# A change to a kernel

A Trainium2 kernel in raw Bass. Each change is traced through the code before it is run; then its result is given, and at the end why.

## The inputs

From the reference program:

~~~python
D_MODEL = 1024
BATCH = 1
SEQ = 512
DEPTH = 2
MIX_WIDTH = D_MODEL
GDN_HEADS = 4
GDN_DK = D_MODEL // 8
GDN_DV = D_MODEL // 8
GDN_CONV = 4
GDN_CHUNK = 64
GDN_QK = GDN_HEADS * GDN_DK
GDN_V = GDN_HEADS * GDN_DV
SC_WIDTH = D_MODEL // 4
SC_CONV = 3
DIFF_HEADS = 4
DIFF_DV = D_MODEL // 16
DIFF_DQK = DIFF_DV // 2
DIFF_QK = DIFF_HEADS * 2 * DIFF_DQK
DIFF_V = DIFF_HEADS * DIFF_DV
ATTN_BLOCK = 128
REL_BUCKETS = 32
REL_MAX_DIST = 128
PEER_HEADS = 8
PEER_KEYS = 128
PEER_EXPERTS = PEER_KEYS * PEER_KEYS
PEER_TOPK = 16
PEER_DKEY = D_MODEL // 4
PEER_BLOCK = 128
EPS = 1e-6
IN_SPLITS = (GDN_QK, GDN_QK, GDN_V, GDN_V, GDN_HEADS, GDN_HEADS,
             SC_WIDTH, SC_WIDTH, SC_WIDTH,
             DIFF_QK, DIFF_QK, DIFF_V)
IN_WIDTH = 2 * GDN_QK + 2 * GDN_V + 2 * GDN_HEADS + 3 * SC_WIDTH + 2 * DIFF_QK + DIFF_V
kernel_name = 'hybrid_gdn_shortconv_diffattn_peer'
_drawn_inputs = setup_inputs
def setup_inputs(seed: int = 0) -> dict:
    key = jax.random.key(seed)
    ks = jax.random.split(key, 20)
    f32 = jnp.float32
    def nrm(k, shape, scale):
        return jax.random.normal(k, shape, f32) * scale
    dt = jnp.exp(jax.random.uniform(ks[6], (DEPTH, GDN_HEADS), f32, math.log(1e-3), math.log(1e-1)))
    return {
        'x': nrm(ks[0], (BATCH, SEQ, D_MODEL), 1.0),
        'rel_bias': nrm(ks[1], (REL_BUCKETS, DIFF_HEADS), 0.5),
        'attn_norm': 1.0 + nrm(ks[2], (DEPTH, D_MODEL), 0.02),
        'w_in': nrm(ks[3], (DEPTH, D_MODEL, IN_WIDTH), D_MODEL ** -0.5),
        'gdn_conv': nrm(ks[4], (DEPTH, GDN_CONV, 2 * GDN_QK + GDN_V), GDN_CONV ** -0.5),
        'gdn_a_log': jnp.log(jax.random.uniform(ks[5], (DEPTH, GDN_HEADS), f32, 1.0, 16.0)),
        'gdn_dt_bias': dt + jnp.log(-jnp.expm1(-dt)),
        'gdn_out_norm': 1.0 + nrm(ks[7], (DEPTH, GDN_DV), 0.02),
        'sc_conv': nrm(ks[8], (DEPTH, SC_CONV, SC_WIDTH), SC_CONV ** -0.5),
        'diff_q_norm': 1.0 + nrm(ks[9], (DEPTH, DIFF_DQK), 0.02),
        'diff_k_norm': 1.0 + nrm(ks[10], (DEPTH, DIFF_DQK), 0.02),
        'diff_lambda': nrm(ks[11], (DEPTH, 4, DIFF_DQK), 0.1),
        'diff_subln': 1.0 + nrm(ks[12], (DEPTH, DIFF_DV), 0.02),
        'w_out': nrm(ks[13], (DEPTH, MIX_WIDTH, D_MODEL), MIX_WIDTH ** -0.5),
        'ffn_norm': 1.0 + nrm(ks[14], (DEPTH, D_MODEL), 0.02),
        'peer_wq': nrm(ks[15], (DEPTH, D_MODEL, PEER_HEADS * PEER_DKEY), D_MODEL ** -0.5),
        'peer_keys': nrm(ks[16], (DEPTH, PEER_HEADS, 2, PEER_KEYS, PEER_DKEY // 2), (PEER_DKEY // 2) ** -0.5),
        'peer_u': nrm(ks[17], (DEPTH, PEER_EXPERTS, D_MODEL), D_MODEL ** -0.5),
        'peer_v': nrm(ks[18], (DEPTH, PEER_EXPERTS, D_MODEL), 0.25),
    }
def setup_inputs(seed=0):
    import zlib
    import numpy as np
    out = dict(_drawn_inputs(seed))
    spreads = {}
    factors = {'gdn_out_norm': 3.085, 'diff_q_norm': 3.234, 'diff_k_norm': 3.213, 'diff_subln': 3.407}
    for name, (base, spread) in spreads.items():
        noise = np.random.default_rng([zlib.crc32(name.encode()), seed]).standard_normal(out[name].shape)
        drawn = base * np.exp(spread * noise) if base else spread * noise
        out[name] = jnp.asarray(drawn.astype(out[name].dtype))
    for name, factor in factors.items():
        out[name] = (out[name] * factor).astype(out[name].dtype)
    return out
~~~

## The kernel

This version passes the check below. Parts that the changes do not touch are left out, as marked.

~~~python
import math
from contextlib import ExitStack
import concourse.bass as bass
import numpy as np
from concourse import mybir
P = 128
D = 1024
SEQ = 512
DEPTH = 2
TILES = SEQ // P
PAIRS = DEPTH * TILES
KC = D // P
EPS = 1e-6
GH = 4
# ... lines 15 to 30 left out
UNIT = 4
# ... lines 32 to 37 left out
PG, PA, P_CW, P_SW, P_ON, P_QG, P_SUB, P_NA, P_DT, P_LAM = 0, 1024, 1032, 1080, 1086, 1214, 1278, 1342, 1346, 1350
# ... lines 39 to 47 left out
WIDE = 2
PIECES = 8
PIECE = KC // PIECES * WIDE * 512
def blocks_of(g):
    return range(WIDE * g, WIDE * g + WIDE)
def banks_of(kind, g, who):
# ... lines 54 to 59 stand in the diff
    out += banks_of("pj", 0, front) + banks_of("pj", 1, front)
    out += [f"xT{i}.{t}" for i in range(3)]
# ... lines 62 to 70 stand in the diff
    out += [f"mT{i}.{k}" for k in tails for i in range(2)]
    for part in score_parts(t):
        for g in part:
            out += banks_of("wq", g, tails)
# ... lines 75 to 97 left out
def buffers():
    loads, arrives, last, count, turn = {}, {}, {}, {}, 0
    for i in range(PIECES * len(WEIGHTS)):
        layer, kept = WEIGHTS[i // PIECES][3][0] // TILES, False
        if i in HELD_AT:
            b = WSLOTS + HELD_AT[i]
            kept = last.get(b, -1) in HELD_AT and WEIGHTS[last[b] // PIECES][3][0] // TILES == layer
# ... lines 105 to 122 left out
def nth(name, k, i=1):
    return TIMES.get(name, 1) * k + i
SELECT = ""
PLAN = {
    0: 'sc:N r4:U r5:U r6:UU r7:U r8:UU r9:UUU r10:U r13:U r14:U r15:U r16:U r18:UU r19:U r20:U',
    1: 'n0:UUUUUUUUU n1:UUUU pj1:UU pj2:U pj3:UUUU xT:UUUUU pj4:R pj5:UUU pj6:UUUUUUU pj7:UU cN:UU kbT:UUUUUU X0:GCU L1:UU L2:UUV L3:UV L4:UVU L5:RUUU L6:UUUUU wT:UUUU vn:VUU sn:V y:UV at1:V at3:V pv3:UUUUU op1:UUUUUU wq0:UUUUUUUUUUUUUUUUU wq1:UU wq2:UUUU wq3:UUUU sc:UUGU r2:CV r3:V r4:V r5:V r6:VV r9:V r12:V r14:V r15:NVU r18:VV r19:V r20:VR',
    2: 'n0:UU n1:UUUUUUUUUUUUUU pj0:UUU pj1:UUVU pj2:UUUUUU pj3:UUUUVUUUUUUUUUUU xT:UUUUUUU pj5:UUUUUUUU pj6:UUUUU pj7:UUUUUU cN:UUVUV kbT:GVU X0:UV L1:UUV L2:UUUU L3:UV L4:UUV L5:UV L6:CUUUUS wT:UUV vn:UUUU sn:V y:VU at1:V at2:UV at3:V pv3:UUU op0:UUU op1:VUUURUUU nm:V wq0:UUUUUUUU wq1:UUUUUU wq2:UU wq3:UUU r2:N r3:V r4:VV r5:VVG r9:C r10:V r11:V r13:V r14:V r15:UUU r16:V r17:V r18:V r20:U turn:U',
    3: 'n0:UUVU pj3:UU xT:URV pj4:V pj6:U pj7:UU conv:VUU cN:UUV kbT:UUUUVUUUUU X0:UV L1:UVUUUUU L2:VUUUUUUU L3:U L4:UUUUUUUU L5:UUVUUUUU L6:UUUV wT:UVUUUUUUUU vn:SUGU sn:C y:UUUVV at1:V at2:UVVR at3:UUUU pv3:UUUVUU op0:UUU op1:UUUUUU wq0:UUUUUUU wq1:UU wq2:UUUUUUUU wq3:UUUUUUUUUUUUU sc:UUUUU r0:V r2:VVV r6:V r7:V r9:VVV r11:GV r13:C r15:V r17:V r19:VV r20:N turn:U',
    4: 'n0:UU n1:UUUUUUU pj0:UUUUUUUUUUUU pj1:UUUUUUUUUUU pj2:UUUUUUUUUUUUUUU pj3:UUU xT:UUU pj4:UUUUUUU pj5:UUUUUUUUU pj6:UUUUUUU pj7:GVUU conv:VU cN:VU kbT:VV X0:URV L1:UUU L2:V L3:V L4:V L5:VU L6:VUU wT:UCUUUVUUS vn:VUUUUU sn:UU y:UUVV at1:UV at2:V at3:UU pv3:U op0:UU op1:VV wq0:UUUUUUU wq1:U wq2:UU wq3:UUUU sc:URUUUU r1:V r3:NV r4:G r5:V r6:V r7:VVC r9:VV r12:VV r14:U r17:UUV r18:VUU r19:UUU r20:V r21:V turn:U',
    5: 'n0:V n1:U pj0:UUUUU pj2:UUUUU pj3:UUU xT:UV pj4:UUU pj5:U pj6:VUU pj7:U conv:RU cN:UUUVV kbT:VUUUU X0:UUUUV L1:UUU L2:VUUUU L3:UUVU L4:UUU L5:UU L6:UUUUVUV wT:GUUS vn:CUUUU sn:UV y:UUUUVUUV pv3:UUUUUUU op0:UUUUUUUUUUU op1:UUUVVU wq0:UUUUUUUUUUUUUUUUUU wq1:UUU wq2:UUUUU wq3:UUU sc:U r4:VV r6:V r9:VV r10:VV r12:GV r13:R r14:CV r16:V r17:V r18:VN r19:V r21:V turn:U',
    6: 'n0:V n1:UUUUUUUUUUU pj0:UUUUU pj1:RVU pj2:UUUUUUUU pj3:UUUUUU xT:UUUUUUUUU pj4:UUUU pj5:UUU pj6:UUUUUU pj7:UUUUUUUU cN:VUV kbT:V X0:VUV L1:GUU L2:UVUUU L3:UV L4:V L5:VUU L6:CUVU wT:VUUSU vn:UVUU sn:V y:UV at1:V at2:UV at3:U pv3:UUUUUUU op0:UUUU op1:UUUUUU wq0:UUU wq1:UUUUUUUUU wq2:UUUUU wq3:UUUUUUUUU sc:VU r2:VV r3:VV r5:R r6:V r9:GVV r10:V r12:V r13:N r14:U r15:C r16:VUVV r19:U turn:U',
    7: 'n0:UUU n1:VU pj1:U pj2:UV pj3:UUUUUUUU pj4:VU pj5:UUU pj6:UU pj7:VUUU conv:VUUUUU cN:UUV kbT:UUUVUU X0:R L1:UUUUUUUUV L2:VUUU L3:V L4:UUUV L5:UVVUUUUUU L6:UUU wT:UUUU vn:GUUUU sn:CV y:SUUUV at1:VVV at2:UVV at3:U pv3:UUUV op0:UUUU op1:UUUUUUVUU nm:UU wq0:UUUU wq1:UUUUUUUUU wq2:UUUUUUUUU wq3:UVU sc:UUV r0:V r1:UVUU r2:UVUV r4:VURU r5:G r6:VUUCV r8:VVN r9:VV r10:VUVUUUUU r11:UU r12:UUUUUURU r13:UUUUV r14:UUVUU r15:UUUUVU r16:UUVUUU r17:UUVUUUUUU r18:UU r19:VUUVUUUUUU r20:UUV r21:UUUUUUUUUUUU turn:UUUUUU',
# ... lines 135 to 152 left out
QUARTER = P // UNIT
WBUFS = 4
AHEAD = 2
def build(nc, x, rel_bias, attn_norm, w_in, gdn_conv, gdn_a_log, gdn_dt_bias, gdn_out_norm, sc_conv, diff_q_norm,
# ... lines 157 to 163 left out
    with ctx:
# ... lines 165 to 168 left out
        hbuf = sb("hbuf", TILES * D)
# ... lines 170 to 176 left out
        proj, projB = sb("proj", IN_W), sb("projB", IN_W)
        par = sb("par", P_W)
        state = sb("state", GH * P)
        strip = sb("strip", 4 * STRIP)
        keyT = sb("keyT", 2 * SEQ)
        vcache = sb("vcache", TILES * 256)
# ... lines 183 to 191 left out
        small = sb("small", 224)
        ar = sb("arena", 4096)
        work = [ctx.enter_context(nc.psum_tensor(f"work{b}", [P, 512], f32)) for b in range(BANKS)]
        accs = ctx.enter_context(nc.psum_tensor("accs", [P, D], f32))
# ... lines 196 to 198 left out
        S = {n: sem(n) for n in (
            "var_ready", "sd_ready", "h1_copied", "h2_copied", "ssq1_ready", "ssq2_ready", "normed1", "normed2",
            "conv_done", "silu_done", "gate_arg", "gate_exp", "gate_ln", "g_ready", "gc_ready",
            "eg_ready", "et_arg", "et_ready", "qk_scaled", "kb_ready", "qg_ready", "kd_ready", "mx_ready", "TT_ready",
# ... lines 203 to 215 left out
        pro_load, pro_bias, pro_misc, pro_pool, pro_dve, pro_pe, pro_scr, pro_done = (sem(n) for n in (
            "pro_load", "pro_bias", "pro_misc", "pro_pool", "pro_dve", "pro_pe", "pro_scr", "pro_done"))
# ... lines 218 to 220 left out
        def v3(ap, b, c):
            return ap.rearrange("p (b c) -> p b c", b=b, c=c)
        def rep(ap, axis, n):
            s = list(ap.shape)
            return ap.unsqueeze(axis).to_broadcast(s[:axis] + [n] + s[axis:])
        def layer(j):
            return j // TILES
# ... lines 228 to 230 left out
        sq, kb, qhT, khT, kbT, qgT = ar[:, 0:1024], ar[:, 1024:1536], ar[:, 1536:2048], ar[:, 2048:2560], ar[:, 2560:3072], ar[:, 3072:3584]
        mxb, tm, mxa, xm, lt, et = ar[:, 0:512], ar[:, 512:1024], qhT, khT, kbT, ar[:, 3584:4096]
        ttm = proj[:, 0:512]
        gbc, nwT, vnew, osb = proj[:, 0:512], mxb, xm, mxa
        qn, kn, vb = proj[:, 0:512], proj[:, 512:1024], proj[:, 1024:1536]
# ... lines 236 to 242 left out
        ssq, var, sd, rstd = small[:, 0:16], small[:, 16:32], small[:, 32:48], small[:, 48:64]
        beta, xa, g, ga1, ga2 = small[:, 64:68], small[:, 68:72], small[:, 72:76], small[:, 76:80], small[:, 80:84]
        gc, gl, eg, egl, ed, gdif = small[:, 84:88], small[:, 88:92], small[:, 92:96], small[:, 96:100], small[:, 100:104], small[:, 104:108]
# ... lines 246 to 252 stand in the diff
        uT = peer_u.rearrange("l e d -> (l e) d")
        vT = peer_v.rearrange("l e d -> (l e) d")
        def wslot(i, n):
# ... lines 256 to 285 left out
        def keys_wide(k):
            return P * (k % TILES + 1)
        block = ctx.enter_context(nc.Block())
        @block.sync
        def _(sp):
            h3, x3 = hbuf[:].rearrange("p (t d) -> p t d", t=TILES), x[0].rearrange("(t p) d -> p t d", p=P)
# ... lines 292 to 309 left out
            for i in range(PIECES * len(WEIGHTS)):
                t, kind, g, who = WEIGHTS[i // PIECES]
                k0 = KC // PIECES * (i % PIECES)
                if i == 4 * PIECES:
                    sp.dma_start(v3(keys_in, 32, P), peer_keys.rearrange("l h p n d -> n (l h p) d")).then_inc(pro_key, 16)
                    sp.dma_start(h3[:, 1:TILES], x3[:, 1:TILES]).then_inc(pro_rest, 16)
# ... lines 316 to 327 left out
            sp.dma_start(out_d[:, 0:TILES - 1], h3[:, 0:TILES - 1]).then_inc(out_done, 16)
            sp.wait_ge(out_ready, 2)
            sp.dma_start(out_d[:, TILES - 1:TILES], h3[:, TILES - 1:TILES]).then_inc(out_done, 16)
            sp.wait_ge(out_done, 32)
        @block.gpsimd
        def _(pool):
            n = [0]
            def link(ins):
# ... lines 336 to 341 stand in the diff
            link(nc.gpsimd.affine_select(out=triu[:], in_=ones[:], compare_op=ALU.is_ge, fill=0.0, base=0, pattern=[[1, P]], channel_multiplier=-1))
            link(nc.gpsimd.affine_select(out=sketch[:, 0:128], in_=ones[:], compare_op=ALU.is_gt, fill=0.0, base=0, pattern=[[1, P]], channel_multiplier=-1))
            link(nc.gpsimd.iota(sketch[:, 128:256].bitcast(i32), [[1, P]], base=0, channel_multiplier=0))
# ... lines 345 to 348 left out
            link(nc.gpsimd.memset(state[:], 0.0))
            link(nc.gpsimd.memset(hist, 0.0))
            link(nc.gpsimd.memset(shist, 0.0))
# ... lines 352 to 375 left out
            def gather(table, idx, row):
                s = row % SLOTS
                nc.gpsimd.indirect_dma_start(ring[:, s * D:(s + 1) * D], None, table, bass.IndirectOffsetOnAxis(ap=idx, axis=0)).then_inc(row_in[s], 16)
# ... lines 379 to 396 left out
        def _(act):
            def filled(name):
                b, o = BANK[name]
                if name in PRODUCT:
                    act.wait_ge(w_used, PRODUCT[name])
                else:
                    act.wait_ge(full[b], FULL[name])
                return work[b]
            def empty(name, dst, cols, scale=None, src=None):
                w = filled(name)
                s = w[:, 0:cols] if src is None else src(w)
                kw = {} if scale is None else {"scale": scale}
                nc.scalar.activation(dst, s, ACT.Copy, **kw).then_inc(free[BANK[name][0]], 1)
            def got(name, dst):
                empty(name, dst, 512)
            def got_normed(name, dst, i):
                w = filled(name)
                for k in range(4):
                    ins = nc.scalar.activation(dst[:, P * k:P * k + P], w[:, P * k:P * k + P], ACT.Copy, scale=par[:, PA + 4 * i + k:PA + 4 * i + k + 1])
                ins.then_inc(free[BANK[name][0]], 1)
            roots = [0]
            def root(n):
                roots[0] += 1
                act.wait_ge(S["var_ready"], roots[0])
                nc.scalar.activation(sd[:, 0:n], var[:, 0:n], ACT.Sqrt).then_inc(S["sd_ready"], 1)
            def coef_blocks(k, q):
# ... lines 423 to 426 left out
                for r in range(UNIT):
                    d, kk = UNIT * (q % WBUFS) + r, UNIT * q + r
                    ins = nc.scalar.activation(wv[:, d * QUARTER:(d + 1) * QUARTER], stack[:], ACT.Copy, scale=coefR[:, kk:kk + 1])
                ins.then_inc(blocks_ready, 1)
# ... lines 431 to 433 left out
            def first_norm(k, src, junk_at):
                nc.scalar.activation(junk_at, src, ACT.Square, accum_out=ssq[:, 0:1]).then_inc(S["ssq1_ready"], 1)
                root(1)
            def front(t, mix):
# ... lines 438 to 446 left out
                if t == TILES:
# ... lines 448 to 451 left out
            def stage_a(t, mix):
                k, X = t, raw(t)
                def proj_out(g):
                    for b in blocks_of(g):
                        mix(f"pj{b}")
                    for f in front_of(t):
                        for b in blocks_of(g):
                            empty(f"pj{b}.{f}", raw(f)[:, b * BLK:(b + 1) * BLK], BLK)
                proj_out(0)
                proj_out(1)
                for i in range(3):
                    empty(f"xT{i}.{k}", v3(conv_x, 12, 131)[:, 4 * i:4 * i + 4, 3:131], 512, src=lambda w: v3(w[:], 4, P))
# ... lines 464 to 467 left out
                nc.scalar.activation(ga1, ga1, ACT.Exp).then_inc(S["gate_exp"], 1)
# ... lines 469 to 474 left out
                got(f"sT0.{k}", sT[:, 0:512])
                empty(f"sT1.{k}", sT[:, 512:768], 256)
                mix("conv")
                empty(f"gcum.{k}", small[:, 84:92], 8)
                act.wait_ge(S["gc_ready"], nth("gc_ready", k))
                nc.scalar.activation(eg, gc, ACT.Exp).then_inc(S["eg_ready"], 1)
                nc.scalar.activation(egl, gl, ACT.Exp).then_inc(S["eg_ready"], 1)
                nc.scalar.activation(ed, gdif, ACT.Exp).then_inc(S["eg_ready"], 1)
                act.wait_ge(S["et_arg"], nth("et_arg", k))
                nc.scalar.activation(et, et, ACT.Exp).then_inc(S["et_ready"], 1)
                for i in range(3):
                    got(f"cN{i}.{k}", proj[:, 512 * i:512 * i + 512])
                mix("cN")
                root(8)
                mix("kbT")
# ... lines 490 to 496 stand in the diff
                    if m == 3:
                        root(16)
                    if m == LEVELS - 1:
                        w = filled(f"dT.{k}")
                        jj = k % TILES
                        nc.scalar.activation(qTa, w[:, 0:256], ACT.Copy)
                        kdst = v3(keyT[:], 2, SEQ)[:, :, jj * P:(jj + 1) * P]
                        nc.scalar.activation(kdst, v3(w[:, 256:512], 2, P), ACT.Copy).then_inc(free[BANK[f"dT.{k}"][0]], 1)
# ... lines 505 to 516 stand in the diff
                for h in range(4):
                    for m in range(2):
                        act.wait_ge(S["lg_ready"], nth("lg_ready", k, 2 * h + m + 1))
                        o = ((h % 2) * 2 + m) * 512
                        nc.scalar.activation(lgs[:, o:o + wide], lgs[:, o:o + wide], ACT.Exp, bias=lneg[:, 2 * h + m:2 * h + m + 1],
                                             accum_out=lsum[:, 2 * h + m:2 * h + m + 1]).then_inc(S["exp_ready"], 1)
                    if h:
                        mix(f"at{h}")
# ... lines 525 to 530 stand in the diff
                empty(f"zT.{k}", nT[:, 768:1024], 256)
            turns = [0]
            def stage_t(t, mix):
                tails = TAILS[t]
# ... lines 535 to 541 left out
                for k in tails:
                    act.wait_ge(S["h2_copied"], nth("h2_copied", k))
                    nc.scalar.activation(junk, n2(k)[:], ACT.Square, accum_out=ssq[:, 0:1]).then_inc(S["ssq2_ready"], 1)
                    root(1)
                for k in tails:
                    for i in range(2):
                        got(f"mT{i}.{k}", nT[:, 512 * i:512 * i + 512])
# ... lines 549 to 552 left out
                for part in score_parts(t):
                    for g in part:
                        for i in blocks_of(g):
                            mix(f"wq{i}")
                        for k in tails:
                            for i in blocks_of(g):
                                got(f"wq{i}.{k}", raw(k)[:, 512 * i:512 * i + 512])
                    for k in tails:
                        for g in part:
                            for i in blocks_of(g):
                                got(f"qT{i}.{k}", qTp[:, 512 * i:512 * i + 512])
                        for g in part:
                            for i in blocks_of(g):
                                got(f"sc{i}.{k}", raw(k)[:, 512 * i:512 * i + 512])
                mix("sc")
                def second_out(g):
                    for f in back_of(t):
                        for b in blocks_of(g):
                            empty(f"pj{b}.{f}", raw(f)[:, b * BLK:(b + 1) * BLK], BLK)
# ... lines 572 to 574 left out
                if t == TILES - 1:
                    act.wait_ge(S["normed2"], nth("normed2", t))
                    act.dma_start(par[:], par_scr[1:2].rearrange("o p n -> p (o n)")).then_inc(S["par_loaded"], 16)
                for k in tails:
                    r = "rs"[len(tails) > 1 and k == tails[-1]]
                    for c in range(2):
# ... lines 581 to 585 left out
                        nc.scalar.activation(b, b, ACT.Exp).then_inc(S["gates_exp"], 1)
# ... lines 587 to 589 left out
            def by_quarter(dst, src, c):
                for q in range(UNIT):
                    for o in range(UNIT):
                        ins = nc.scalar.activation(halves(dst, c)[quarter(o), q, :], src[quarter(q), columns(c, o)], ACT.Copy)
                return ins
# ... lines 595 to 606 left out
            def exps():
                act.wait_ge(pro_misc, 16 * 17)
                for l in range(DEPTH):
                    na = par_of(l)[:, P_NA:P_NA + 4]
                    nc.scalar.activation(na, na, ACT.Exp).then_inc(pro_exp, 1)
                act.wait_ge(pro_lam, 1)
                nc.scalar.activation(small[:, 0:4], small[:, 0:4], ACT.Exp).then_inc(pro_exp, 1)
# ... lines 614 to 618 left out
            def keys_back(i0):
                act.wait_ge(pro_strip, 64)
                for i in range(i0, i0 + 4):
                    act.wait_ge(pro_pe, 9 + i)
                    nc.scalar.activation(keys_out[:, 512 * i:512 * i + 512], idle[i % 4], ACT.Copy).then_inc(pro_keyT, 1)
# ... lines 624 to 633 stand in the diff
            def step(t):
                def mix(name):
                    if t == 0:
# ... lines 637 to 657 left out
        def _(pe):
# ... lines 659 to 663 left out
            def filled(name, ins):
                ins.then_inc(full[BANK[name][0]], 1)
            def out_of(name):
                b, o = BANK[name]
                pe.wait_ge(free[b], o)
            def flip(name, blocks, cols=P):
                w = fill(name)
                for i, s in enumerate(blocks):
                    ins = nc.tensor.transpose(w[:, i * P:(i + 1) * P], s, ident[:])
                filled(name, ins)
            def blocks(ap, n):
                return [ap[:, i * P:(i + 1) * P] for i in range(n)]
            def heads(name, pairs):
                w = fill(name)
                for i, (l, r) in enumerate(pairs):
                    ins = nc.tensor.matmul(w[:, i * P:(i + 1) * P], l, r, start=True, stop=True)
                filled(name, ins)
            def rows_v(k, q, row):
# ... lines 682 to 686 left out
                for c in range(2):
                    for r in range(UNIT):
                        d, s = UNIT * (q % WBUFS) + r, (row + r) % SLOTS
                        ins = nc.tensor.matmul(acc[c][quarter(r), :], wv[:, d * QUARTER:(d + 1) * QUARTER], ring[:, s * D + 512 * c:s * D + 512 * c + 512],
                                               start=(q == 0), stop=(q == 2 * NV - 1))
                ins.then_inc(usedV, 1)
            def product(kind, g, who, left, n):
                names = banks_of(kind, g, who)
                deep = KC // PIECES
                for piece in range(PIECES):
                    i = FIRST_ITEM[kind, g, who[0]] + piece
                    pe.wait_ge(*piece_in(i))
                    for kc in range(deep * piece, deep * piece + deep):
                        for k in who:
                            for b in blocks_of(g):
                                name = f"{kind}{b}.{k}"
                                w = fill(name) if kc == 0 else work[BANK[name][0]]
                                ins = nc.tensor.matmul(w[:, 0:n], left(k, kc), wslot(i, WIDE * n)[:, kc % deep, n * (b % WIDE):n * (b % WIDE) + n],
                                                       start=(kc == 0), stop=(kc == KC - 1))
                                if kc == KC - 1 and name != names[-1]:
                                    filled(name, ins)
                    ins.then_inc(w_used, 1)
            def first_left(k, kc):
                return (nTk if k % 2 else nT[:])[:, kc * P:(kc + 1) * P]
            def stage_a(t, mix):
# ... lines 712 to 714 left out
                for f in front:
                    pe.wait_ge(S["normed1"], nth("normed1", f))
                    for i in range(2):
                        flip(f"nT{i}.{f}", blocks((n2A if f % 2 else proj)[:, 512 * i:512 * i + 512], 4))
                for f in front:
                    for i in range(2):
                        out_of(f"nT{i}.{f}")
                for b in range(8):
# ... lines 723 to 725 left out
                    if b == 3:
                        for f in front:
                            for i in range(4):
                                out_of(f"pj{i}.{f}")
                        for i in range(3):
                            flip(f"xT{i}.{k}", blocks(X[:, 512 * i:512 * i + 512], 4))
                        mix("xT")
                for f in front:
                    for b in range(4, 8):
                        out_of(f"pj{b}.{f}")
                flip(f"sT0.{k}", blocks(X[:, C_SC:C_SC + 512], 4))
                flip(f"sT1.{k}", blocks(X[:, C_SC + 512:C_SC + 768], 2))
                mix("conv")
# ... lines 739 to 741 left out
                filled(f"gcum.{k}", nc.tensor.matmul(w[:, 4:8], ones[:], g, start=True, stop=True))
                pe.wait_ge(S["g_ready"], nth("g_ready", k, 2))
                heads(f"grow.{k}", [(gbc[:, h * P:(h + 1) * P], triu[:]) for h in range(GH)])
                pe.wait_ge(S["silu_done"], nth("silu_done", k))
                for i in range(3):
                    flip(f"cN{i}.{k}", blocks(conv_y[:, 512 * i:512 * i + 512], 4))
                mix("cN")
                pe.wait_ge(S["qk_scaled"], nth("qk_scaled", k))
                flip(f"qhT.{k}", blocks(qn, 4))
                flip(f"khT.{k}", blocks(kn, 4))
                pe.wait_ge(S["kb_ready"], nth("kb_ready", k))
                flip(f"kbT.{k}", blocks(kb, 4))
                mix("kbT")
                for n in ("qhT", "khT", "kbT"):
# ... lines 756 to 763 stand in the diff
                for m in range(1, LEVELS):
                    mx = (mxa, mxb)[m % 2]
                    if m == LEVELS - 1:
                        pe.wait_ge(S["dqk_ready"], nth("dqk_ready", k))
                        flip(f"dT.{k}", blocks(X[:, C_DQ:C_DQ + 512], 4))
                    pe.wait_ge(S["mx_ready"], nth("mx_ready", k, m + 1))
                    out_of(f"D{m-1}.{k}" if m > 1 else f"X0.{k}")
                    heads(f"X{m}.{k}", [(mx[:, h * P:(h + 1) * P], tm[:, h * P:(h + 1) * P]) for h in range(GH)])
                    mix(f"L{m}")
                    out_of(f"X{m}.{k}")
                    if m == 1:
                        pe.wait_ge(S["TT_ready"], nth("TT_ready", k))
                    else:
                        out_of(f"DT{m-1}.{k}")
                    if m < LEVELS - 1:
                        heads(f"D{m}.{k}", [(ttm[:, h * P:(h + 1) * P], xm[:, h * P:(h + 1) * P]) for h in range(GH)])
# ... lines 780 to 794 stand in the diff
                pe.wait_ge(S["at_ready"], nth("at_ready", k))
# ... lines 796 to 803 stand in the diff
                out_of(f"dT.{k}")
                pe.wait_ge(S["kv_stored"], nth("kv_stored", k))
                wide = keys_wide(k)
                def logits(h):
                    for m in range(2):
# ... lines 809 to 811 left out
                        filled(name, nc.tensor.matmul(w[:, 0:wide], qTa[o:o + 32, b * P:(b + 1) * P], keyT[o:o + 32, b * SEQ:b * SEQ + wide], start=True, stop=True))
                def turned(h):
                    pe.wait_ge(S["attn_ready"], nth("attn_ready", k, h + 1))
                    o = (h % 2) * 1024
                    flip(f"aT{h}.{k}", blocks(lgs[:, o:o + wide], wide // P))
                def values(h):
                    out_of(f"aT{h}.{k}")
                    w = fill(f"pv{h}.{k}")
                    for kt in range(wide // P):
                        ins = nc.tensor.matmul(w[:, 0:64], aTs[:, 512 * (h % 2) + kt * P:512 * (h % 2) + (kt + 1) * P],
                                               vcache[:, kt * 256 + 64 * h:kt * 256 + 64 * h + 64], start=(kt == 0), stop=(kt == wide // P - 1))
                    filled(f"pv{h}.{k}", ins)
                logits(0)
                pe.wait_ge(S["y_ready"], nth("y_ready", k))
                flip(f"yT.{k}", blocks(osb, 4))
# ... lines 827 to 837 left out
                flip(f"zT.{k}", blocks(od, 2))
            def stage_t(t, mix):
                tails = TAILS[t]
                for k in tails:
                    out_of(f"yT.{k}")
                    out_of(f"zT.{k}")
# ... lines 844 to 848 left out
                for k in tails:
                    pe.wait_ge(S["normed2"], nth("normed2", k))
                    for i in range(2):
                        flip(f"mT{i}.{k}", blocks(n2(k)[:, 512 * i:512 * i + 512], 4))
                for k in tails:
                    for i in range(2):
                        out_of(f"mT{i}.{k}")
                for part in score_parts(t):
# ... lines 857 to 861 left out
                    for k in tails:
                        for i in part_blocks:
                            out_of(f"wq{i}.{k}")
                            flip(f"qT{i}.{k}", blocks(raw(k)[:, 512 * i:512 * i + 512], 4))
                        pe.wait_ge(S["keys_loaded"], 16 * (1 + sum(bool(TAILS[s]) for s in range(t))))
                        for i in part_blocks:
                            out_of(f"qT{i}.{k}")
                            heads(f"sc{i}.{k}", [(qTp[:, 512 * i + a * P:512 * i + (a + 1) * P], keysT[:, 512 * i + a * P:512 * i + (a + 1) * P]) for a in range(4)])
                mix("sc")
                for f in back_of(t):
                    pe.wait_ge(S["normed1"], nth("normed1", f))
                    for i in range(2):
                        flip(f"nT{i}.{f}", blocks(second[:, 512 * i:512 * i + 512], 4))
                    for i in range(2):
                        out_of(f"nT{i}.{f}")
# ... lines 877 to 881 left out
            def tap_columns():
# ... lines 883 to 885 left out
                for b in range(2):
                    ins = nc.tensor.transpose(accs[:, 128 + b * 8:134 + b * 8], sctaps[0:6, b * P:(b + 1) * P], ident[0:6, 0:6])
                ins.then_inc(pro_taps, 1)
# ... lines 889 to 899 left out
            def key_columns(i0):
                pe.wait_ge(pro_key, 16)
                for i in range(i0, i0 + 4):
                    pe.wait_ge(pro_act, min(8, i + 5))
                    if i >= 4:
                        pe.wait_ge(pro_keyT, i - 3)
                    for a in range(4):
                        b = 4 * i + a
                        ins = nc.tensor.transpose(idle[i % 4][:, a * P:(a + 1) * P], keys_in[:, b * P:(b + 1) * P], ident[:])
                    ins.then_inc(pro_pe, 1)
# ... lines 910 to 920 stand in the diff
            def step(t):
                def mix(name):
                    if t == 0:
# ... lines 924 to 935 left out
        def _(dve):
            count = {}
            V = nc.vector
            def link(ins, signal="dve_chain"):
                if isinstance(signal, str):
                    count[signal] = count.get(signal, 0) + 1
                    signal = (S[signal], count[signal])
                ins.then_inc(signal[0], 1)
                dve.wait_ge(*signal)
            def filled(name):
                b, o = BANK[name]
                if name in PRODUCT:
                    dve.wait_ge(w_used, PRODUCT[name])
                else:
                    dve.wait_ge(full[b], FULL[name])
                return work[b], (free[b], o)
# ... lines 952 to 963 left out
            def dot(k, kk, row):
                if k and kk % HALF == 0:
                    dve.wait_ge(S["coef_ready"], nth("coef_ready", k - 1, kk // HALF + 1))
# ... lines 967 to 969 left out
                V.tensor_tensor_reduce(out=rw, in0=rw, in1=n2U[:], scale=1.0, scalar=0.0, op0=ALU.mult, op1=ALU.add,
                                       accum_out=hid[:, kk:kk + 1]).then_inc(usedU, 1)
            def top16(n, w, src, vals, inds, mix, r, o0):
                for part in range(2):
                    o = 8 * part
                    for i in range(n):
                        ins = V.max(out=vals[:, 16 * i + o:16 * i + o + 8], in_=src[:, w * i:w * i + w])
                    link(ins)
                    mix(f"{r}{o0 + 3 * part}")
                    for i in range(n):
                        ins = V.max_index(out=inds[:, 16 * i + o:16 * i + o + 8], in_max=vals[:, 16 * i + o:16 * i + o + 8], in_values=src[:, w * i:w * i + w])
                    link(ins)
                    if part == 0:
                        mix(f"{r}{o0 + 1}")
                    if part == 0:
                        for i in range(n):
                            ins = V.match_replace(out=src[:, w * i:w * i + w], in_to_replace=vals[:, 16 * i:16 * i + 8],
                                                  in_values=src[:, w * i:w * i + w], imm_value=-3e38)
                        link(ins)
# ... lines 989 to 993 left out
            def stage_a(t, mix):
                k, X = t, raw(t)
                jj, front = k % TILES, front_of(t)
                last = jj == TILES - 1
# ... lines 998 to 1001 left out
                link(V.tensor_copy(x3[:, :, 0:3], v3(hist, 12, 3)))
                for f in front:
                    if f % 2:
                        link(V.tensor_copy(n2A[:], cut(hbuf, D, f % TILES)), "h1_copied")
# ... lines 1006 to 1012 left out
                if k == TILES:
                    dve.wait_ge(S["par_loaded"], 16)
                cw = v3(par[:, P_CW:P_CW + 48], 12, TAPS)
                def tap(t):
                    link(V.tensor_tensor(t3, x3[:, :, t:t + P], rep(cw[:, :, t], 2, P), ALU.mult))
                    link(V.tensor_tensor(y3, y3, t3, ALU.add), "conv_done" if t == TAPS - 1 else "dve_chain")
                link(V.tensor_tensor(y3, x3[:, :, 0:P], rep(cw[:, :, 0], 2, P), ALU.mult))
# ... lines 1020 to 1036 left out
                link(V.tensor_copy(v3(gbc, 4, P), rep(g, 2, P)), "g_ready")
                link(V.memset(hist, 0.0) if last else V.tensor_copy(v3(hist, 12, 3), x3[:, :, P:P + 3]))
# ... lines 1039 to 1044 left out
                link(V.tensor_copy(s3[:, :, 0:2], v3(shist, 2, 2)))
                link(V.tensor_tensor(s3[:, :, 2:P + 2], v3(sT[:, 256:512], 2, P), v3(sT[:, 512:768], 2, P), ALU.mult))
                link(V.tensor_tensor(ya, s3[:, :, 0:P], rep(sw[:, :, 0], 2, P), ALU.mult))
                for i in range(1, SC_TAPS):
                    link(V.tensor_tensor(yb, s3[:, :, i:i + P], rep(sw[:, :, i], 2, P), ALU.mult))
                    link(V.tensor_tensor(ya, ya, yb, ALU.add))
                link(V.tensor_tensor(nT[:, 512:768], ya_at, sT[:, 0:256], ALU.mult), "ysc_ready")
                link(V.memset(shist, 0.0) if last else V.tensor_copy(v3(shist, 2, 2), s3[:, :, P:P + 2]))
                mix("conv")
                emptied(f"gcum.{k}")
                link(V.tensor_tensor(gdif, gl, gc, ALU.subtract), "gc_ready")
                w, fr = filled(f"grow.{k}")
                link(V.tensor_tensor(v3(et, 4, P), v3(w[:], 4, P), rep(gc, 2, P), ALU.subtract), fr)
                link(V.tensor_scalar(et, et, 0.0, None, ALU.min), "et_arg")
                mix("cN")
                emptied(f"cN0.{k}")
                emptied(f"cN1.{k}")
                qk = proj[:, 0:1024]
                squares(sq, qk, 8, P)
                root(8, 1.0)
                link(V.tensor_scalar(rstd[:, 0:4], rstd[:, 0:4], P ** -0.5, None, ALU.mult))
                link(V.tensor_tensor(v3(qk, 8, P), v3(qk, 8, P), rep(rstd[:, 0:8], 2, P), ALU.mult), "qk_scaled")
                dve.wait_ge(S["gb_sig"], nth("gb_sig", k))
                link(V.tensor_tensor(v3(kb, 4, P), v3(kn, 4, P), rep(beta, 2, P), ALU.mult), "kb_ready")
                emptied(f"cN2.{k}")
                link(V.tensor_tensor(v3(vb, 4, P), v3(vb, 4, P), rep(beta, 2, P), ALU.mult))
# ... lines 1071 to 1079 stand in the diff
                link(V.tensor_tensor(lt, w[:], et, ALU.mult), fr)
                w, fr = filled(f"qk.{k}")
                link(V.tensor_tensor(et, w[:], et, ALU.mult), fr)
                link(V.tensor_tensor(v3(et, 4, P), v3(et, 4, P), rep(triu[:], 1, 4), ALU.mult), "at_ready")
                def level(m):
                    link(V.scalar_tensor_tensor(out=v3((mxa, mxb)[m % 2], 4, P), in0=rep(depth[:], 1, 4), scalar=m + 1.0, in1=v3(lt, 4, P),
                                                op0=ALU.is_equal, op1=ALU.mult), "mx_ready")
                level(0)
                level(1)
# ... lines 1089 to 1095 stand in the diff
                    if m + 1 < LEVELS:
                        level(m + 1)
                    mix(f"L{m}")
                    if m == 2:
                        squares(dsq, dqk, 16, 32)
                    if m == 3:
                        root(16, 32)
                        link(V.tensor_tensor(v3(dqk, 16, 32), v3(dqk, 16, 32), rep(rstd[:, 0:16], 2, 32), ALU.mult))
                        d4 = dqk.rearrange("p (a b c) -> p a b c", a=2, b=8)
                        link(V.tensor_tensor(d4, d4, rep(v3(par[:, P_QG:P_QG + 64], 2, 32), 2, 8), ALU.mult), "dqk_ready")
                    if m < LEVELS - 1:
                        w, fr = filled(f"D{m}.{k}")
                        link(V.tensor_tensor(tm, tm, w[:], ALU.subtract), fr)
                    w, fr = filled(f"DT{m}.{k}")
                    link(V.tensor_tensor(ttm, ttm, w[:], ALU.subtract), fr)
                mix("wT")
                mix("vn")
                w, fr = filled(f"sn.{k}")
                link(V.tensor_tensor(v3(state[:], 4, P), v3(state[:], 4, P), rep(egl, 2, P), ALU.mult))
                link(V.tensor_tensor(state[:], state[:], w[:], ALU.add), fr)
                if last:
                    link(V.memset(state[:], 0.0))
                mix("sn")
                emptied(f"oo.{k}")
                squares(dsq, osb, 4, P)
                root(4, P)
                link(V.tensor_tensor(v3(osb, 4, P), v3(osb, 4, P), rep(rstd[:, 0:4], 2, P), ALU.mult))
                link(V.tensor_tensor(v3(osb, 4, P), v3(osb, 4, P), rep(par[:, P_ON:P_ON + P], 1, 4), ALU.mult))
# ... lines 1124 to 1126 left out
                def logits(h):
                    if h >= 2:
                        filled(f"aT{h-2}.{k}")
                    for m in range(2):
                        w, fr = filled(f"lg{h}{m}.{k}")
                        i = 2 * h + m
                        o = ((h % 2) * 2 + m) * 512
                        link(V.tensor_tensor_reduce(out=lgs[:, o:o + wide], in0=w[:, 0:wide],
                                                    in1=strip[:, (h + 1) * STRIP - wide:(h + 1) * STRIP], scale=1.0, scalar=-3e38,
# ... lines 1136 to 1158 left out
                link(V.tensor_tensor(v3(od, 4, 64), v3(od, 4, 64), rep(rstd[:, 0:4], 2, 64), ALU.mult))
                link(V.tensor_tensor(v3(od, 4, 64), v3(od, 4, 64), rep(par[:, P_SUB:P_SUB + 64], 1, 4), ALU.mult), "yd_ready")
            def stage_t(t, mix):
# ... lines 1162 to 1164 left out
                for k in tails:
                    for i in range(2):
                        w, fr = filled(f"op{i}.{k}")
                        hh = hbuf[:, k % TILES * D + 512 * i:k % TILES * D + 512 * i + 512]
                        link(V.tensor_tensor(hh, hh, w[:], ALU.add), fr)
                for k in tails:
                    link(V.tensor_copy(n2(k)[:], cut(hbuf, D, k % TILES)), "h2_copied")
# ... lines 1172 to 1188 left out
            def select(t, k, c, mix):
# ... lines 1190 to 1201 left out
                def pick(h0, heads, mix, signal, last):
# ... lines 1203 to 1217 left out
                    for half, e in ((0, ea), (1, eb)):
# ... lines 1219 to 1224 left out
                        link(V.tensor_tensor(o4, o4, rep(i4[:, :, half, :], 2, TOPK), ALU.mult))
# ... lines 1226 to 1241 left out
                link(V.tensor_tensor(v3(of_half(gateU[k % 2][:], HALF), PH // 2, TOPK), b3, rep(gr, 2, TOPK), ALU.mult))
                mix(f"{r}{o + 10}")
            def sums_in(k):
                dve.wait_ge(usedV, 2 * NV * (k + 1))
                hh = cut(hbuf, D, k % TILES)
# ... lines 1247 to 1285 left out
            def plink(ins):
                n[0] += 1
                ins.then_inc(pro_chain, 1)
                dve.wait_ge(pro_chain, n[0])
            def prepare():
# ... lines 1291 to 1295 left out
                plink(V.tensor_copy(iota16, sketch[:, 640:656].bitcast(i32)))
# ... lines 1297 to 1303 left out
                for l in range(DEPTH):
                    dl = lam2[:, l * P:(l + 1) * P]
                    for i in range(2):
                        plink(V.tensor_tensor(dl[:, 64 * i:64 * i + 32], dl[:, 64 * i:64 * i + 32], dl[:, 64 * i + 32:64 * i + 64], ALU.mult))
                        plink(V.tensor_reduce(small[:, 2 * l + i:2 * l + i + 1], dl[:, 64 * i:64 * i + 32], AX, ALU.add))
                V.memset(small[:, 4:5], 0.0).then_inc(pro_lam, 1)
# ... lines 1310 to 1318 left out
                V.tensor_copy(v3(bias_wide[0:BUCKETS], 4, P), rep(bias_of[0:BUCKETS], 2, P)).then_inc(pro_dve, 1)
                dve.wait_ge(pro_exp, 3)
                for l in range(DEPTH):
                    pl = par_of(l)
                    init = 0.8 - 0.6 * math.exp(-0.3 * l)
                    lam = pl[:, P_LAM:P_LAM + 1]
                    plink(V.tensor_scalar(pl[:, P_NA:P_NA + 4], pl[:, P_NA:P_NA + 4], -1.0, None, ALU.mult))
# ... lines 1326 to 1332 stand in the diff
            steps(step)
_INS = ["x", "rel_bias", "attn_norm", "w_in", "gdn_conv", "gdn_a_log", "gdn_dt_bias", "gdn_out_norm", "sc_conv", "diff_q_norm",
        "diff_k_norm", "diff_lambda", "diff_subln", "w_out", "ffn_norm", "peer_wq", "peer_keys", "peer_u", "peer_v"]
def _bucket_onehot():
# ... lines 1337 to 1365 left out
~~~

## The check

Each version is built for the chip and then run in the instruction-level simulator with its race detector on. The run must end, and the outputs must be finite and agree with the reference within bounds. A version can fail by a data race, a semaphore race, a deadlock, NaN or inf, wrong values, a read of memory that it has not written, or a refusal by the build. The simulator fills memory that was never written with NaN and refuses most reads of bytes that still belong to an earlier tile. The race detector takes semaphore waits and drains, with what follows from them, as order. Queue order serves between TensorE's matmuls and transposes, except in the row-tile case below; on another engine it does not order a compute instruction's write after an earlier compute instruction's read, whatever the distance. It also counts as data races, when nothing orders them, two engines on one PSUM bank and 32-partition quadrant, reads included; two matmuls from different row tiles of one tiling mode into one bank and quadrant; and two Pool instructions in which different Q7 cores both read or both write the same 16 partitions, the cores being counted from each operand's start partition. A wait on an engine's compute instruction covers its earlier compute instructions. Most reads of SBUF or PSUM bytes last written under another tensor's name are refused, padding included.

## Change 1, to the kernel above

~~~diff
--- before.py
+++ after.py
@@ -54,6 +54,8 @@
     return [f"{kind}{b}.{k}" for k in who for b in blocks_of(g)]
 def score_parts(t):
     return ((0,), (1,)) if t == 0 else ((0, 1),)
+def opens(t):
+    return t % TILES == 0
 def order_of_banks(t):
     front, out = front_of(t), []
     out += [f"nT{i}.{k}" for k in front for i in range(2)]
@@ -62,9 +64,9 @@
     out += banks_of("pj", 2, front) + banks_of("pj", 3, front)
     out += [f"{n}.{t}" for n in
             ["sT0", "sT1", "gcum", "grow"]
-            + ["cN0", "cN1", "cN2", "qhT", "khT", "kbT", "kk", "qk", "qgT", "X0"]
+            + ["cN0", "cN1", "cN2", "qhT", "khT", "kbT", "kk", "qk"] + ([] if opens(t) else ["qgT"]) + ["X0"]
             + [f"{n}{m}" for m in range(1, LEVELS - 1) for n in ("X", "D", "DT")] + ["dT", "X6", "DT6"]
-            + ["wT", "vn", "oo", "sn", "lg00", "lg01", "yT", "lg10", "lg11"]
+            + ([] if opens(t) else ["wT"]) + ["vn", "oo", "sn", "lg00", "lg01", "yT", "lg10", "lg11"]
             + [n for h in range(2) for n in (f"aT{h}", f"lg{h+2}0", f"lg{h+2}1", f"pv{h}")] + ["aT2", "pv2", "aT3", "pv3", "zT"]]
     tails = TAILS[t]
     out += banks_of("op", 0, tails)
@@ -246,7 +248,7 @@
         lmax, lneg, lsum, lrec = small[:, 108:116], small[:, 116:124], small[:, 124:132], small[:, 132:140]
         lcoef, gsum = small[:, 140:144], small[:, 146:154]
         grec = small[:, 154:162]
-        hist, shist, iota16 = small[:, 162:198], small[:, 198:202], small[:, 202:218]
+        hist, shist, iota16, spare = small[:, 162:198], small[:, 198:202], small[:, 202:218], small[:, 218:219]
         w_in_d = w_in.rearrange("l (k p) n -> l p k n", p=P)
         w_out_d = w_out.rearrange("l (k p) n -> l p k n", p=P)
         wq_d = peer_wq.rearrange("l (k p) n -> l p k n", p=P)
@@ -336,6 +338,7 @@
                 n[0] += 1
                 ins.then_inc(pro_pool, 1)
                 pool.wait_ge(pro_pool, n[0])
+            link(nc.gpsimd.memset(spare, 0.0))
             link(nc.gpsimd.memset(ident[:], 0.0))
             link(nc.gpsimd.affine_select(out=ident[:], in_=ident[:], compare_op=ALU.not_equal, fill=1.0, base=0, pattern=[[-1, P]], channel_multiplier=1))
             link(nc.gpsimd.memset(ones[:], 1.0))
@@ -490,7 +493,8 @@
                 got(f"qhT.{k}", qhT)
                 got(f"khT.{k}", khT)
                 got(f"kbT.{k}", kbT)
-                got(f"qgT.{k}", qgT)
+                if not opens(k):
+                    got(f"qgT.{k}", qgT)
                 mix("X0")
                 for m in range(1, LEVELS):
                     mix(f"L{m}")
@@ -505,12 +509,14 @@
                         nc.scalar.activation(vcache[:, jj * 256:jj * 256 + 256], X[:, C_DV:C_DV + 256], ACT.Copy).then_inc(S["kv_stored"], 1)
                     got(f"X{m}.{k}", xm)
                 mix("wT")
-                empty(f"wT.{k}", nwT, 512, scale=-1.0)
+                if not opens(k):
+                    empty(f"wT.{k}", nwT, 512, scale=-1.0)
                 got(f"vn.{k}", vnew)
                 mix("vn")
                 got(f"oo.{k}", osb)
                 root(4)
                 mix("sn")
+                table(ACT.Exp)
                 got(f"yT.{k}", nT[:, 0:512])
                 mix("y")
                 wide = keys_wide(k)
@@ -525,6 +531,7 @@
                         empty(f"aT{h-1}.{k}", aTs[:, 512 * ((h - 1) % 2):512 * ((h - 1) % 2) + wide], wide)
                         empty(f"pv{h-1}.{k}", od[:, 64 * (h - 1):64 * h], 64, scale=lrec[:, 2 * h - 2:2 * h - 1])
                 empty(f"aT3.{k}", aTs[:, 512:512 + wide], wide)
+                table(ACT.Sqrt)
                 empty(f"pv3.{k}", od[:, 192:256], 64, scale=lrec[:, 6:7])
                 mix("pv3")
                 root(4)
@@ -624,10 +631,14 @@
             def prepare(name):
                 if name == "pj2":
                     exps()
-                if name == "conv":
+                if name == "cN":
                     strips_out()
-                if name in ("at1", "at2"):
-                    keys_back(4 * int(name[2]) - 4)
+                if name in ("sn", "at1"):
+                    keys_back(4 * (name == "at1"))
+            def table(function):
+                nc.scalar.activation(spare, spare, function)
+            act.wait_ge(pro_pool, 1)
+            table(ACT.Square)
             act.drain().then_inc(act_end, 1)
             act.wait_ge(step_go, 1)
             act.sem_inc(met, 1)
@@ -756,8 +767,9 @@
                     out_of(f"{n}.{k}")
                 heads(f"kk.{k}", [(khT[:, h * P:(h + 1) * P], kbT[:, h * P:(h + 1) * P]) for h in range(GH)])
                 heads(f"qk.{k}", [(khT[:, h * P:(h + 1) * P], qhT[:, h * P:(h + 1) * P]) for h in range(GH)])
-                pe.wait_ge(S["qg_ready"], nth("qg_ready", k))
-                flip(f"qgT.{k}", blocks(qn, 4))
+                if not opens(k):
+                    pe.wait_ge(S["qg_ready"], k - k // TILES)
+                    flip(f"qgT.{k}", blocks(qn, 4))
                 pe.wait_ge(S["mx_ready"], nth("mx_ready", k))
                 heads(f"X0.{k}", [(mxa[:, h * P:(h + 1) * P], ident[:]) for h in range(GH)])
                 mix("X0")
@@ -780,15 +792,18 @@
                     heads(f"DT{m}.{k}", [(xm[:, h * P:(h + 1) * P], ttm[:, h * P:(h + 1) * P]) for h in range(GH)])
                 out_of(f"DT{LEVELS-1}.{k}")
                 pe.wait_ge(S["kd_ready"], nth("kd_ready", k))
-                heads(f"wT.{k}", [(kb[:, h * P:(h + 1) * P], ttm[:, h * P:(h + 1) * P]) for h in range(GH)])
+                if not opens(k):
+                    heads(f"wT.{k}", [(kb[:, h * P:(h + 1) * P], ttm[:, h * P:(h + 1) * P]) for h in range(GH)])
                 mix("wT")
-                out_of(f"wT.{k}")
-                out_of(f"qgT.{k}")
+                if not opens(k):
+                    out_of(f"wT.{k}")
+                    out_of(f"qgT.{k}")
                 w = fill(f"vn.{k}")
                 for h in range(GH):
                     s = slice(h * P, (h + 1) * P)
-                    nc.tensor.matmul(w[:, s], ttm[:, s], vb[:, s], start=True, stop=False)
-                    ins = nc.tensor.matmul(w[:, s], nwT[:, s], state[:, s], start=False, stop=True)
+                    ins = nc.tensor.matmul(w[:, s], ttm[:, s], vb[:, s], start=True, stop=opens(k))
+                    if not opens(k):
+                        ins = nc.tensor.matmul(w[:, s], nwT[:, s], state[:, s], start=False, stop=True)
                 filled(f"vn.{k}", ins)
                 mix("vn")
                 out_of(f"vn.{k}")
@@ -796,8 +811,9 @@
                 w = fill(f"oo.{k}")
                 for h in range(GH):
                     s = slice(h * P, (h + 1) * P)
-                    nc.tensor.matmul(w[:, s], qgT[:, s], state[:, s], start=True, stop=False)
-                    ins = nc.tensor.matmul(w[:, s], et[:, s], vnew[:, s], start=False, stop=True)
+                    if not opens(k):
+                        nc.tensor.matmul(w[:, s], qgT[:, s], state[:, s], start=True, stop=False)
+                    ins = nc.tensor.matmul(w[:, s], et[:, s], vnew[:, s], start=opens(k), stop=True)
                 filled(f"oo.{k}", ins)
                 heads(f"sn.{k}", [(kn[:, h * P:(h + 1) * P], vnew[:, h * P:(h + 1) * P]) for h in range(GH)])
                 mix("sn")
@@ -910,11 +926,11 @@
             def prepare(name):
                 if name == "pj2":
                     tap_columns()
-                if name == "conv":
+                if name == "cN":
                     bias_strips()
-                if name in ("at1", "at2"):
-                    key_columns(4 * int(name[2]) - 4)
-            pe.wait_ge(pro_pool, 2)
+                if name in ("sn", "y"):
+                    key_columns(4 * (name == "y"))
+            pe.wait_ge(pro_pool, 3)
             pe.drain().then_inc(pe_end, 1)
             pe.wait_ge(step_go, 1)
             pe.sem_inc(met, 1)
@@ -1071,9 +1087,10 @@
                 mix("kbT")
                 dve.wait_ge(S["eg_ready"], nth("eg_ready", k, 3))
                 filled(f"qhT.{k}")
-                link(V.tensor_tensor(v3(qn, 4, P), v3(qn, 4, P), rep(eg, 2, P), ALU.mult), "qg_ready")
-                filled(f"kbT.{k}")
-                link(V.tensor_tensor(v3(kb, 4, P), v3(kb, 4, P), rep(eg, 2, P), ALU.mult))
+                if not opens(k):
+                    link(V.tensor_tensor(v3(qn, 4, P), v3(qn, 4, P), rep(eg, 2, P), ALU.mult), "qg_ready")
+                    filled(f"kbT.{k}")
+                    link(V.tensor_tensor(v3(kb, 4, P), v3(kb, 4, P), rep(eg, 2, P), ALU.mult))
                 link(V.tensor_tensor(v3(kn, 4, P), v3(kn, 4, P), rep(ed, 2, P), ALU.mult), "kd_ready")
                 dve.wait_ge(S["et_ready"], nth("et_ready", k))
                 w, fr = filled(f"kk.{k}")
@@ -1089,7 +1106,8 @@
                 mix("X0")
                 w, fr = filled(f"X0.{k}")
                 link(V.tensor_tensor(v3(tm, 4, P), rep(ident[:], 1, 4), v3(w[:], 4, P), ALU.subtract), fr)
-                filled(f"qgT.{k}")
+                if not opens(k):
+                    filled(f"qgT.{k}")
                 link(V.tensor_tensor(v3(ttm, 4, P), rep(ident[:], 1, 4), v3(mxa, 4, P), ALU.subtract), "TT_ready")
                 dqk = X[:, C_DQ:C_DQ + 512]
                 for m in range(1, LEVELS):
@@ -1326,7 +1344,7 @@
                     plink(V.tensor_tensor(lam, small[:, 2 * l + 1:2 * l + 2], small[:, 2 * l:2 * l + 1], ALU.subtract))
                     plink(V.tensor_scalar(lam, lam, -init, None, ALU.add))
                 V.memset(small[:, 5:6], 0.0).then_inc(pro_done, 1)
-            dve.wait_ge(pro_pool, 13)
+            dve.wait_ge(pro_pool, 14)
             dve.wait_ge(pro_load, 16)
             dve.wait_ge(pro_gain, 16)
             meet()
~~~

### Trace

1. Diff in order.
- `opens(t)` is new: true for t = 0 and 4.
- `order_of_banks` drops `qgT` and `wT` for opening tiles, so `BANK`, `FULL` and `free` counts shift.
- `spare = small[:, 218:219]` is a new name. Pool gains a first `memset(spare, 0.0)` on `pro_pool`.
- ACT skips `got(qgT)` and `empty(wT)` on opening tiles, and gains `table(Exp)`, `table(Sqrt)` and `table(Square)`.
- `strips_out` moves from conv to cN, and `keys_back` from at1/at2 to sn/at1.
- PE skips the `qgT` flip, the `wT` product and the state terms of `vn` and `oo`. Its `qg_ready` target becomes `k - k // TILES`. `bias_strips` moves to cN, `key_columns` to sn/y. `pro_pool` wait goes 2 to 3.
- DVE puts the `qn` scaling, `filled(kbT)` and the `kb` scaling under `if not opens(k)`, likewise `filled(qgT)`. Its `pro_pool` wait goes 13 to 14.

2. Arithmetic of the opening tiles. Is the state zero there? Pool runs `memset(state[:], 0.0)` at the start, and for jj = 3 DVE runs `link(V.memset(state[:], 0.0))`. So at k = 0 and k = 4 the terms `nwT·state` and `qgT·state` are zero, and dropping them keeps the values.

3. Accumulation flags. For `vn` on an opening tile each head has one matmul with `start=True, stop=opens(k)`, so stop is true. For `oo` the sole matmul has `start=opens(k)`, true. On k = 1 the pairs are start/no stop, then no start/stop, as before. `ins` is bound on both paths. The groups hold.

4. `qg_ready` counts. DVE increments it once for each k in 1, 2, 3, 5, 6, 7, reaching 1 to 6. PE waits k - k//4: 1, 2, 3 for k = 1, 2, 3, then 4, 5, 6 for k = 5, 6, 7. Last trip k = 7 gives 7 - 1 = 6. `link` uses its own `count`, so DVE waits on the same numbers. These agree.

5. Bank counts. `qgT` and `wT` leave the order list for k = 0 and 4 and no printed `fill`, `filled`, `got`, `empty` or `out_of` names them there: PE's `out_of(wT)` and `out_of(qgT)`, ACT's two calls and DVE's `filled(qgT)` are each guarded. No missing key is seen.

6. Removed block on DVE: which waits went with it? Before the change the sequence was `filled(qhT)`, write `qn`, `filled(kbT)`, write `kb`, write `kn`. `filled(kbT)` waits on PE's `kbT` flip. PE issues `flip(qhT, qn)`, `flip(khT, blocks(kn, 4))`, then `wait kb_ready`, `flip(kbT, kb)`. A wait on `kbT` covers the earlier `khT` flip, so it was what ordered the write of `kn` after PE's read of `kn`.

7. Trip k = 0 after the change. DVE executes `mix("kbT")`, `wait eg_ready >= 3`, `filled(qhT.0)`, then at once `kn *= ed` ("kd_ready"). `kn` is `proj[:, 512:1024]`, and the `khT` flip reads those same bytes. What orders the write after that read? `filled(qhT.0)` waits on the increment of the last `qhT` transpose; the four `khT` transposes come after it on PE, so that wait says nothing about them. The question stays open pending the other waits.

8. The other waits in front of that write:
- `eg_ready` comes from ACT instructions issued before ACT's `got(cN0)`, so they precede the flips of `qn` and `kn`.
- `gb_sig` belongs to the gates; its increment is in left-out lines, so it likely does not cover `khT`.
- `emptied(cN2)` waits on ACT's copy, which followed PE's `cN2` flip, issued before `mix("cN")` and so before `khT`.
- The `link` waits are DVE's own.
- `et_ready`, `filled(kk)` and `filled(qk)` all stand after the `kn` write.

9. Could `mix("kbT")` close it? Its DVE body is left out. At step 0 `PLAN[0]` lists only `sc` and `r` places, so no rows are worked at kbT; PE's and ACT's preparations act on pj2, cN, sn, y and at1. Nothing printed makes DVE wait for PE's `khT` flip there. At k = 4 the plan has `kbT:VV`, which is value-row work for an earlier tile; it too names no `khT` wait.

10. Timing against order. PE waits `qk_scaled` before the flips, and DVE then does `kb` and `vb`, so the flip may often be finished by the time `kn` is rewritten. That would keep values right, yet it is no order. The Trainium skill's overview page states the engines run independently and synchronize only through semaphores. The detector asks for such an order between a PE read and a DVE write; none exists. The pair is unordered for k = 0 and again for k = 4.

11. Other dropped waits. `kb` is no longer rewritten on opening tiles, so the `kbT` flip has no rival there. `qn` likewise: `ttm` is `proj[:, 0:512]`, the bytes of `qn`, and is written at `TT_ready`. With `filled(qgT)` gone, the last PE read of `qn` is the `qhT` flip, covered by `filled(qhT)`. Closed. `lt` overlays `kbT` and is written after `filled(kk)`, whose matmuls read `kbT`; `mxa` overlays `qhT` and comes after `filled(qk)`. Closed.

12. `table`. `spare` is written by Pool first; ACT waits `pro_pool >= 1` before the first use. Values go 0, then exp and square root in turn: finite. Consecutive uses are in-place on one column; between Exp and Sqrt ACT waits `lg_ready` and the aT flips, which follow DVE waits on later ACT work (`exp_ready` on the printed side). Column 218 lies within 224 and outside the printed names.

13. Moved preparation. PE at sn does `key_columns(0)`, ACT at sn `keys_back(0)` waits `pro_pe` 9 to 12; PE at y waits `pro_keyT` 1 to 4, which ACT reaches at sn; ACT at at1 waits 13 to 16. `bias_strips` at cN precedes PE's `qk_scaled` wait, and ACT reaches cN after its gots. No cycle shows, though the bodies of the idle banks are left out. `pro_pool` 2 to 3 and 13 to 14 follow the added memset.

14. Weighing. The arithmetic, flags, counts and banks hold. The loss of `filled(kbT)` leaves DVE's `kn` write unordered with PE's `khT` read of `kn` on opening tiles, on every schedule as far as semaphores go, first at tile 0. The forecast is that the race detector will report that pair.

Verdict before the run: it fails with a data race (chance of passing: 5 in 100).

### Result

The version failed with a data race.

~~~text
RaceCondition: Single-core race (core 0)
WRITE(proj) without proper synchronization with prior op READ(proj) which is PE instruction #135, but this WRITE is only synchronized with PE instructions through #134.
Prior Instruction I-11726 :  PE Matmult wait:S[bank_free1]>=5 out=[dt.float32@work1_set:[[512, 128], [1, 128]]] in=[dt.float32@ident_set:[[128, 128], [1, 128]], dt.float32@proj_set+512:[[3592, 128], [1, 128]]] start_tensor_calc=True stop_tensor_calc=True is_transpose=True tile_size=(128, 128) tile_position=(0, 0) 
Current Instruction I-19545 : DVE TensorTensor wait:S[bank_full0]>=5 out=[dt.float32@proj_set+512:[[3592, 128], [1, 512]]] in=[dt.float32@proj_set+512:[[3592, 128], [1, 512]], dt.float32@small_set+100:[[224, 128], [1, 4], [0, 128]]] op=AluOpType.mult  update:S[kd_ready]++1
~~~

## Trying a fix

Steps 6, 7 and 14 found it. PE #135, reading `proj` at offset 512 into `work1`, is the first `khT` transpose. The DVE write updating `kd_ready` waits only for `bank_full0` >= 5, the `qhT` fill, reaching #134. `filled(f"kbT.{k}")` must stand outside the guard.

~~~diff
--- before.py
+++ after.py
@@ -1090,5 +1090,6 @@
                 if not opens(k):
                     link(V.tensor_tensor(v3(qn, 4, P), v3(qn, 4, P), rep(eg, 2, P), ALU.mult), "qg_ready")
-                    filled(f"kbT.{k}")
+                filled(f"kbT.{k}")
+                if not opens(k):
                     link(V.tensor_tensor(v3(kb, 4, P), v3(kb, 4, P), rep(eg, 2, P), ALU.mult))
                 link(V.tensor_tensor(v3(kn, 4, P), v3(kn, 4, P), rep(ed, 2, P), ALU.mult), "kd_ready")
~~~

Every tile again waits for the `kbT` flip, whose completion covers all `khT` reads, before `kn` is scaled. The wait raises no count. It adds no cycle: PE's flip needs `kb_ready`, which DVE gave earlier, and its bank is freed as before the change. The `qn` and `kb` scalings stay skipped on opening tiles. The remaining risk is a second fault hidden behind this one, in the moved preparation or in `table`, whose surroundings are partly left out. Chance of passing: 82 in 100.

The patched version produced NaN or inf.

~~~text
NonfiniteError: dt.float32@small_set+218:[[224, 128], [1, 1]]_acted has 128 nonfinite elements, 100%
~~~

### A second try, on top of the first

The first fault is gone: the run no longer names `proj`, and another fault that it hid shows. The message names `small` at column 218, which is `spare`, as activated and nonfinite in all 128 partitions. `table` reads and writes `spare` in place, so values carry over from tile to tile. `table(ACT.Square)` leaves 0. Each tile then applies `Exp` and `Sqrt`, so x becomes exp(x/2), which always exceeds x. After `Sqrt` the values of tiles 0 to 6 are 1, 1.65, 2.28, 3.13, 4.78, 10.9 and about 231. The `Exp` of tile 7 is then exp(231), beyond fp32, hence inf. Step 12 looked at the kinds of function and not at their repetition. The repair must keep old results out of the argument; one place, inside `table`, serves all three functions.

~~~diff
--- before.py
+++ after.py
@@ -637,5 +637,5 @@
                     keys_back(4 * (name == "at1"))
             def table(function):
-                nc.scalar.activation(spare, spare, function)
+                nc.scalar.activation(spare, spare, function, scale=0.0)
             act.wait_ge(pro_pool, 1)
             table(ACT.Square)
~~~

With scale 0.0 each argument is zero times a finite number, so `Square` and `Sqrt` give 0 and `Exp` gives 1, on every tile. Pool's memset still supplies the first finite value. Functions, accesses, waits and counts stay as they are, so the calls still name the same functions in the same order. Tile 7 was the last at which the inf could arise, so most of the schedule may already have run; wrong values or a late fault could still show. Chance of passing: 90 in 100.

The patched version passed the check.

The passing run confirms both hunks together; the patched version was not run on a chip. The previous run, with the wait alone, no longer reported the race. The patch cures both faults and keeps the dropped products and table calls. "must stand outside the guard" is too strong: on an opening tile `filled(f"khT.{k}")` would do, and the `kbT` wait could then have stayed under its guard, where the rewrite of `kb` needs it. No printed line but `table` reads `spare`, so the inf is not seen to reach an output; the second hunk makes the scratch value finite. For "about 231" and "exp(231)", the recount gives 232.

## Why change 1 failed

A wait on a PE compute instruction covers its earlier compute instructions, as the check's text states, and says nothing about later ones. Before the change, `filled(f"kbT.{k}")` stood on every tile between the flips and the rewrite of `kn`, and so ordered that rewrite too. The second rule is that an instruction run in place, with nothing rewriting its operand in between, feeds its result to its next run, so bounds must hold over all repetitions. Before the change there was no `table` and no `spare`.

On the race, a chip would be exposed too: the overview page says engines synchronize only through semaphores and calls unsynced concurrent access a real hazard. Transposes still streaming could take scaled columns.

The trace in hindsight. Steps 6 and 7 decided the race. The first message settles the question they opened, including what step 8 left to unprinted `gb_sig` lines and step 9 to the unprinted `mix` body.

Step 12 is false at "Values go 0, then exp and square root in turn: finite." It judged one turn and not eight. The race came first and hid this; once it was gone, the check reported `spare` as nonfinite.

Step 12's ordering of Exp before Sqrt leans partly on left-out DVE lines.

To carry over. When work is made conditional, ask of each wait inside the block which later access outside it the wait also ordered, here the rewrite of `kn` after the PE flip. For an instruction repeated in place, iterate its values over all its runs.
